# Filler matmuls at the end of the attention loop, and a new place for the sum-of-squares matmuls in the tensor engine's program

A Trainium2 kernel in raw Bass, reviewed for correctness before it was run.

## The reference

~~~python
import math
import jax, jax.numpy as jnp
from jax import lax
import numpy as np
D_MODEL = 1024
BATCH = 1
SEQ = 1024
DEPTH = 1
CHUNK = 64
WINDOW = 128
WIN_CHUNKS = WINDOW // CHUNK
KEY_BLOCK = WIN_CHUNKS * CHUNK
HEAD_DIM = 64
ATTN_WIDTH = D_MODEL // 2
N_Q_HEADS = ATTN_WIDTH // HEAD_DIM
N_KV_HEADS = 2
Q_PER_KV = N_Q_HEADS // N_KV_HEADS
KV_WIDTH = N_KV_HEADS * HEAD_DIM
POOL_WIDTH = D_MODEL - ATTN_WIDTH
POOL_WINDOWS = (2, 4, 8, 16)
N_POOL_GROUPS = len(POOL_WINDOWS)
POOL_GROUP_DIM = POOL_WIDTH // N_POOL_GROUPS
IN_WIDTH = ATTN_WIDTH + 2 * KV_WIDTH + POOL_WIDTH
MIX_WIDTH = ATTN_WIDTH + POOL_WIDTH
D_FF = -(-8 * D_MODEL // (3 * 256)) * 256
N_BUCKETS = 32
MAX_DISTANCE = 128
EPS = 1e-6
NEG_INF = -1e30
N_MOD = 6
kernel_name = "hybrid_swa_sink_pool_block"
def rmsnorm(x, gain):
    xf = x.astype(jnp.float32)
    y = xf * lax.rsqrt(jnp.mean(xf * xf, axis=-1, keepdims=True) + EPS)
    return (y * gain.astype(jnp.float32)).astype(x.dtype)
def t5_bucket(rel):
    nb = N_BUCKETS // 2
    base = (rel > 0).astype(jnp.int32) * nb
    n = jnp.abs(rel)
    max_exact = nb // 2
    nf = jnp.maximum(n, 1).astype(jnp.float32)
    large = max_exact + (jnp.log(nf / max_exact) / math.log(MAX_DISTANCE / max_exact)
                         * (nb - max_exact)).astype(jnp.int32)
    large = jnp.minimum(large, nb - 1)
    return base + jnp.where(n < max_exact, n, large)
def band(xc):
    n_chunks = xc.shape[1]
    pad_rest = ((0, 0),) * (xc.ndim - 2)
    parts = []
    for s in range(WIN_CHUNKS - 1, -1, -1):
        parts.append(jnp.pad(xc[:, :n_chunks - s], ((0, 0), (s, 0)) + pad_rest))
    return jnp.concatenate(parts, axis=2)
def sliding_window_attention(q, k, v, q_gain, k_gain, sinks, rel_bias_table):
    B, S = q.shape[0], q.shape[1]
    n_chunks = S // CHUNK
    q = rmsnorm(q.reshape(B, S, N_Q_HEADS, HEAD_DIM), q_gain)
    k = rmsnorm(k.reshape(B, S, N_KV_HEADS, HEAD_DIM), k_gain)
    v = v.reshape(B, S, N_KV_HEADS, HEAD_DIM)
    qc = q.reshape(B, n_chunks, CHUNK, N_KV_HEADS, Q_PER_KV, HEAD_DIM)
    kb = band(k.reshape(B, n_chunks, CHUNK, N_KV_HEADS, HEAD_DIM))
    vb = band(v.reshape(B, n_chunks, CHUNK, N_KV_HEADS, HEAD_DIM))
    scores = jnp.einsum('bcqkgd,bcpkd->bckgqp', qc, kb,
                        preferred_element_type=jnp.float32) * (HEAD_DIM ** -0.5)
    qi = jnp.arange(CHUNK)[:, None]
    kj = jnp.arange(KEY_BLOCK)[None, :]
    rel = kj - (WIN_CHUNKS - 1) * CHUNK - qi
    bias = rel_bias_table.astype(jnp.float32)[t5_bucket(rel)]
    bias = jnp.transpose(bias, (2, 0, 1)).reshape(N_KV_HEADS, Q_PER_KV, CHUNK, KEY_BLOCK)
    scores = scores + bias[None, None]
    src_chunk = jnp.arange(n_chunks)[:, None] - (WIN_CHUNKS - 1) + jnp.arange(KEY_BLOCK)[None, :] // CHUNK
    valid = src_chunk >= 0
    scores = jnp.where(valid[None, :, None, None, None, :], scores, NEG_INF)
    sink = jnp.broadcast_to(sinks.astype(jnp.float32).reshape(1, 1, N_KV_HEADS, Q_PER_KV, 1, 1),
                            scores.shape[:-1] + (1,))
    probs = jax.nn.softmax(jnp.concatenate([scores, sink], axis=-1), axis=-1)[..., :-1]
    out = jnp.einsum('bckgqp,bcpkd->bcqkgd', probs.astype(vb.dtype), vb)
    return out.reshape(B, S, ATTN_WIDTH)
def multiscale_pool(p, w_pool, pool_scale):
    B, S = p.shape[0], p.shape[1]
    pf = p.reshape(B, S, N_POOL_GROUPS, POOL_GROUP_DIM).astype(jnp.float32)
    cs = jnp.cumsum(pf, axis=1)
    t = jnp.arange(S)
    outs = []
    for g, w in enumerate(POOL_WINDOWS):
        csg = cs[:, :, g]
        lagged = jnp.pad(csg[:, :S - w], ((0, 0), (w, 0), (0, 0)))
        count = jnp.minimum(t + 1, w).astype(jnp.float32)[None, :, None]
        outs.append((csg - lagged) / count - pf[:, :, g])
    mixed = jnp.stack(outs, axis=2).astype(p.dtype)
    y = jnp.einsum('bsgc,gcd->bsgd', mixed, w_pool)
    return y.reshape(B, S, POOL_WIDTH) * pool_scale
def setup_inputs(seed: int = 0) -> dict:
    key = jax.random.key(seed)
    ks = jax.random.split(key, 20)
    f32 = jnp.float32
    nrm = lambda k, shape, s: jax.random.normal(k, shape, f32) * s
    return {
        "x": nrm(ks[0], (BATCH, SEQ, D_MODEL), 1.0),
        "c": nrm(ks[1], (BATCH, D_MODEL), 1.0),
        "w_ada": nrm(ks[2], (DEPTH, D_MODEL, N_MOD * D_MODEL), 0.5 * D_MODEL ** -0.5),
        "b_ada": nrm(ks[3], (DEPTH, N_MOD * D_MODEL), 0.1),
        "norm1_gain": 1.0 + nrm(ks[4], (DEPTH, D_MODEL), 0.05),
        "w_in": nrm(ks[5], (DEPTH, D_MODEL, IN_WIDTH), D_MODEL ** -0.5),
        "q_gain": 1.0 + nrm(ks[6], (DEPTH, HEAD_DIM), 0.05),
        "k_gain": 1.0 + nrm(ks[7], (DEPTH, HEAD_DIM), 0.05),
        "attn_sinks": nrm(ks[8], (DEPTH, N_Q_HEADS), 0.5),
        "rel_bias_table": nrm(ks[9], (N_BUCKETS, N_Q_HEADS), 0.5),
        "w_pool": nrm(ks[10], (DEPTH, N_POOL_GROUPS, POOL_GROUP_DIM, POOL_GROUP_DIM), POOL_GROUP_DIM ** -0.5),
        "pool_scale": 1.0 + nrm(ks[11], (DEPTH, POOL_WIDTH), 0.1),
        "attn_out_gain": 1.0 + nrm(ks[12], (DEPTH, ATTN_WIDTH), 0.05),
        "pool_out_gain": 1.0 + nrm(ks[13], (DEPTH, POOL_WIDTH), 0.05),
        "w_out": nrm(ks[14], (DEPTH, MIX_WIDTH, D_MODEL), MIX_WIDTH ** -0.5),
        "norm2_gain": 1.0 + nrm(ks[15], (DEPTH, D_MODEL), 0.05),
        "w_gate": nrm(ks[16], (DEPTH, D_MODEL, D_FF), D_MODEL ** -0.5),
        "w_up": nrm(ks[17], (DEPTH, D_MODEL, D_FF), D_MODEL ** -0.5),
        "w_down": nrm(ks[18], (DEPTH, D_FF, D_MODEL), D_FF ** -0.5),
    }
def reference(x, c, w_ada, b_ada, norm1_gain, w_in, q_gain, k_gain, attn_sinks, rel_bias_table,
              w_pool, pool_scale, attn_out_gain, pool_out_gain, w_out, norm2_gain,
              w_gate, w_up, w_down):
    c_act = jax.nn.silu(c)
    for layer in range(DEPTH):
        mod = c_act @ w_ada[layer] + b_ada[layer]
        shift1, scale1, gate1, shift2, scale2, gate2 = [m[:, None, :] for m in jnp.split(mod, N_MOD, axis=-1)]
        h = rmsnorm(x, norm1_gain[layer]) * (1.0 + scale1) + shift1
        proj = h @ w_in[layer]
        q = proj[..., :ATTN_WIDTH]
        k = proj[..., ATTN_WIDTH:ATTN_WIDTH + KV_WIDTH]
        v = proj[..., ATTN_WIDTH + KV_WIDTH:ATTN_WIDTH + 2 * KV_WIDTH]
        p = proj[..., ATTN_WIDTH + 2 * KV_WIDTH:]
        attn_out = sliding_window_attention(q, k, v, q_gain[layer], k_gain[layer],
                                            attn_sinks[layer], rel_bias_table)
        pool_out = multiscale_pool(p, w_pool[layer], pool_scale[layer])
        merged = jnp.concatenate([rmsnorm(attn_out, attn_out_gain[layer]),
                                  rmsnorm(pool_out, pool_out_gain[layer])], axis=-1)
        x = x + gate1 * (merged @ w_out[layer])
        h2 = rmsnorm(x, norm2_gain[layer]) * (1.0 + scale2) + shift2
        ffn = (jax.nn.silu(h2 @ w_gate[layer]) * (h2 @ w_up[layer])) @ w_down[layer]
        x = x + gate2 * ffn
    return x
_drawn_inputs = setup_inputs
def setup_inputs(seed=0):
    import zlib
    import numpy as np
    out = dict(_drawn_inputs(seed))
    spreads = {}
    factors = {'norm1_gain': 4.099,
     'q_gain': 8.0,
     'k_gain': 8.0,
     'attn_sinks': 8.0,
     'attn_out_gain': 5.202,
     'pool_out_gain': 5.202,
     'norm2_gain': 4.005}
    for name, (base, spread) in spreads.items():
        noise = np.random.default_rng([zlib.crc32(name.encode()), seed]).standard_normal(out[name].shape)
        drawn = base * np.exp(spread * noise) if base else spread * noise
        out[name] = __import__('jax').numpy.asarray(drawn.astype(out[name].dtype))
    for name, factor in factors.items():
        out[name] = (out[name] * factor).astype(out[name].dtype)
    return out
~~~

## The kernel before

This version passed the check below.

Parts that the change does not touch are left out, as marked.

~~~python
import math
from contextlib import ExitStack
import numpy as np
import concourse.bass as bass
from concourse import mybir
ALU = mybir.AluOpType
ACT = mybir.ActivationFunctionType
AX = mybir.AxisListType
F32 = mybir.dt.float32
F32R = mybir.dt.float32r
P = 128
EPS = 1e-6
NEG = -1e30
CHUNK = 64
HD = 64
NQ = 8
NKV = 2
BUCKETS = 32
MAXDIST = 128
WINDOWS = (2, 4, 8, 16)
HALO = 16
def bucket_onehot():
# ... lines 23 to 35 left out
def build_program(nc, x, c, w_ada, b_ada, norm1_gain, w_in, q_gain, k_gain, attn_sinks, rel_bias_table,
                  w_pool, pool_scale, attn_out_gain, pool_out_gain, w_out, norm2_gain, w_gate, w_up,
                  w_down, identity, onehot, inv_count, out):
    SEQ, D = x.shape[1], x.shape[2]
    NT = SEQ // P
    KT = D // P
    QW = NQ * HD
    KVW = 2 * NKV * HD
    PW = D - QW
    IN = QW + KVW + PW
    NP = len(WINDOWS)
    NPR = NQ // 2
    F = w_gate.shape[2]
    NF = F // P
    NPAIR = NF // 2
    HALF = 512
    NH = D // HALF
    RING = 4
# ... lines 54 to 57 left out
    rel_dram = nc.dram_tensor("rel_scratch", (NQ, CHUNK, 3 * CHUNK), F32, kind="Internal").ap()
    mixed_dram = nc.dram_tensor("mixed_scratch", (NT, P, KT * P), F32, kind="Internal").ap()
    with ExitStack() as ctx:
        def sb(name, shape, dt=F32, at=None):
            return (at or ctx).enter_context(nc.sbuf_tensor(name, shape, dt))
        def sem(name):
            return ctx.enter_context(nc.semaphore(name))
# ... lines 65 to 92 left out
        KB = 1024
        BASE = nc.sbuf_base
        RAW = BASE + 96 * KB
        XIN = RAW + 32 * KB
        MIX = XIN + 16 * KB
        GU = XIN + 32 * KB
# ... lines 99 to 150 left out
        ps = ctx.enter_context(nc.psum_tensor("ps", [P, 8, HALF], F32))
# ... lines 152 to 158 left out
        QG = BA + 6 * KT
        KG = QG + 1
        NV = KG + 1
        SCALE1, SHIFT1, GATE1, SHIFT2, SCALE2, GATE2 = 1, 0, 2, 3, 4, 5
        BG = (GATE1, SCALE2, SHIFT2)
        ADA = (SCALE1, SHIFT1, *BG, GATE2)
        pieces = [(mm, k) for mm in BG for k in range(KT)]
        FOLDS = (3, 5, 5, 5, 5, 1, 0, 0)
        SCALED = ((), (), (), (), (), (0, 1, 2), (3, 4, 5), (6, 7))
        DVE_FIRST = ((0, 2, 4, 6, 7), tuple(range(KT)))
        SUMMED = {2: GATE1, 4: SCALE2, 6: SHIFT2}
# ... lines 170 to 216 left out
        q_chain, kv_chain, p_chain = sem("q_chain"), sem("kv_chain"), sem("p_chain")
        q_evac, kv_evac, p_evac = sem("q_evac"), sem("kv_evac"), sem("p_evac")
        sqqk_done = sem("sqqk_done")
        ssqk_done = sem("ssqk_done")
# ... lines 221 to 338 left out
        def _(act):
# ... lines 340 to 448 left out
            for it in range(NT + 2):
# ... lines 450 to 456 left out
                if it < NT:
                    act.wait_ge(q_chain, it + 1)
                    if it >= 1:
                        act.wait_ge(qkn_done, it)
                    act.activation(qkv[:, 0:QW], bank(2), ACT.Copy).then_inc(q_evac, 1)
                    if it >= 1:
                        act.wait_ge(ssqk_done, it)
                    act.wait_ge(q_evac, it + 1)
                    act.activation(sq_qk[:, 0:NQ, :].rearrange("p h d -> p (h d)"), qkv[:, 0:QW], ACT.Square)
                if 0 <= z:
# ... lines 467 to 619 left out
        def _(pool):
# ... lines 621 to 650 left out
            for it in range(NT + 2):
                a, z = it - 1, it - 2
                if 0 <= a < NT:
# ... lines 654 to 658 left out
                    E = HALO + P
# ... lines 660 to 943 left out
                    for d in range(2):
                        last = dve.tensor_tensor(kn[:, :, d, :], kv,
                                                 rs_qk[:, NQ:].unsqueeze(2).broadcast_to([P, NKV, HD]), ALU.mult)
                    last.then_inc(qkn_done, 1)
                if 0 <= z:
                    dve.wait_ge(sqm_done, z + 1)
                    s = sq_m[:, :, :].rearrange("p (g k) t -> p g k t", g=2)
                    link(dve.tensor_tensor(s[:, :, 0:2, :], s[:, :, 0:2, :], s[:, :, 2:4, :], ALU.add))
                    if z >= 1:
                        dve.wait_ge(ssm_ps, z)
                    dve.tensor_tensor(sq_s[:, :, :], s[:, :, 0, :], s[:, :, 1, :], ALU.add).then_inc(sqs_done, 1)
                if it in SUMMED:
                    take(SUMMED[it], (0, 1))
                    if SUMMED[it] == SCALE2:
                        gain_columns(a2, 2, N2)
                if it < NT:
                    for n in range(sum(FOLDS[:it]), sum(FOLDS[:it + 1])):
                        fold(n)
                    if it < NT - 1:
                        scale_wo(it)
                if it == NT:
                    wo_low(6)
                    wo_low(7)
            def h2_rows(t):
                dve.wait_ge(x2T_done, t + 1)
                for k in range(KT):
                    last = dve.tensor_scalar(xn2[t % 2][:, k * P:(k + 1) * P], ps[:, 4 + k // 4, (k % 4) * P:(k % 4 + 1) * P],
                                             a2[:, k:k + 1], mod_col[:, 3, k:k + 1], ALU.mult, ALU.add)
                last.then_inc(h2_evac, 1)
                dve.wait_ge(h2hi_done, t + 1)
                tok = slice(t * P, (t + 1) * P)
                dve.tensor_tensor(h_lo[:, :, tok], xn2[t % 2][:, :].rearrange("p (k t) -> p k t", k=KT),
                                  h_hi[:, :, tok].bitcast(F32), ALU.subtract).then_inc(h2_done, 1)
            mixed_sum(0, 1)
            for t in range(1, NT):
                if t + 1 < NT:
                    mixed_sum(t + 1, 0)
                mixed_sum(t, 1)
                h2_rows(t - 1)
                if t <= KT // 2:
                    fold_gate2(2 * t - 2)
                    fold_gate2(2 * t - 1)
            h2_rows(NT - 1)
            take_gate2()
            def gated(f, par, q, n, first=False):
                dve.wait_ge(silu_done, 2 * f + n + 1)
                dve.wait_ge(up_chain, 2 * f + n + 1)
                if not first:
                    dve.wait_ge(actlo_done, 2 * f + n)
                dve.tensor_tensor(act_f[:, :], silu_sb[:, :], bank(2 * n + 1), ALU.mult).then_inc(actf_done, 1)
                dve.wait_ge(acthi_done, 2 * f + n + 1)
                tok = slice(n * HALF, (n + 1) * HALF)
                dve.tensor_tensor(act_lo[:, par, q, tok], act_f[:, :], act_hi[:, par, q, tok].bitcast(F32),
                                  ALU.subtract).then_inc(actlo_done, 1)
            def add_down(p):
                for j in range(NT * NH):
                    t, n = j // NH, j % NH
                    dve.wait_ge(down_chain, NT * NH * p + j + 1)
                    xt = x1[:, t, n * HALF:(n + 1) * HALF]
                    dve.tensor_tensor(xt, xt, bank(4 + j % 4), ALU.add).then_inc(down_evac, 1)
            def pair_step(p, par):
                for n in range(2):
                    gated(2 * p, par, 0, n)
                add_down(p - 1)
                for n in range(2):
                    gated(2 * p + 1, par, 1, n)
            gated(0, 0, 0, 0, first=True)
            gated(0, 0, 0, 1)
            gated(1, 0, 1, 0)
            gated(1, 0, 1, 1)
            with dve.Fori(0, (NPAIR - 1) // 2) as j:
                pair_step(2 * j + 1, 1)
                pair_step(2 * j + 2, 0)
            add_down(NPAIR - 1)
        @block.tensor
        def _(pe):
            def mm3(dst, s_hi, s_lo, m_hi, m_lo, start, stop):
                pe.matmul(dst, s_hi, m_hi, start=start, stop=False)
                pe.matmul(dst, s_hi, m_lo, start=False, stop=False)
                return pe.matmul(dst, s_lo, m_hi, start=False, stop=stop)
            def sum_partitions(order, banks):
                pe.wait_ge(ada_used, KT * (order - 1))
                for n, b in enumerate(banks):
                    last = pe.matmul(bank(b), ones[:, :], acc[:, order % 2, n * HALF:(n + 1) * HALF],
                                     start=True, stop=True)
                last.then_inc(red_done, 1)
            def sum_columns(order, b):
                pe.wait_ge(ada_used, KT * (order - 1))
                for k in range(KT):
                    last = pe.matmul(bank(b)[:, k:k + 1], acc[:, order % 2, k * P:(k + 1) * P], ones[:, 0:1],
                                     start=True, stop=True)
                last.then_inc(red_done, 1)
            pe.wait_ge(c_in, 32)
            pe.transpose(bank(3)[:, 0:KT], vrow[0:KT, :], ident[0:KT, 0:KT]).then_inc(c_ps, 1)
            def column_piece(v, b, k, start):
                pe.wait_ge(ada_in[v][k], 16)
                for m in range(KT):
                    pe.matmul(bank(b)[:, m:m + 1], first_view(v, k)[:, m * P:(m + 1) * P], cact[:, 0, k:k + 1],
                              start=start and m == 0, stop=False)
            def column_rest(v, b):
                pe.wait_ge(acc1_done, v + 1)
                for m in range(KT):
                    last = pe.matmul(bank(b)[:, m:m + 1], acc[:, v, m * P:(m + 1) * P], ones[:, 0:1],
                                     start=v == 1 and m == 0, stop=m == KT - 1)
                last.then_inc(red_done, 1)
            def sum_ada(order, banks):
                if ADA[order] == GATE1:
                    sum_partitions(order, banks)
                else:
                    sum_columns(order, banks[0])
            def transpose_x(t, z):
                pe.wait_ge(xn_done, t + 1)
                if t >= 2:
                    pe.wait_ge(h_evac, t)
                if z >= 0:
                    pe.wait_ge(o_evac, 2 * z + 2)
                for k in range(KT):
                    last = pe.transpose(x_transposed(t, k), xn[:, t % 2, k * P:(k + 1) * P], ident[:, :])
                last.then_inc(xT_done, 1)
            pe.wait_ge(cact_done, 1)
            column_piece(0, 4, 1, True)
            column_piece(0, 4, 3, False)
            column_piece(0, 4, 5, False)
            pe.wait_ge(vrow_in, 16 * 9)
            pe.transpose(bank(7)[:, 0:NV], vrow[0:NV, :], ident[0:NV, 0:NV]).then_inc(vcol_ps, 1)
            pe.wait_ge(table_in, 32)
            pe.matmul(bank(6)[0:NQ, 0:3 * CHUNK], table_sb, onehot_sb, start=True, stop=True).then_inc(rel_ps, 1)
            pe.wait_ge(set_pool, 1)
            column_rest(0, 4)
            transpose_x(0, -1)
            def keep_busy(n):
                for _ in range(n):
                    pe.matmul(bank(2)[:, 0:P], ones[:, :], ones[:, :], start=True, stop=True)
            keep_busy(16)
            column_rest(1, 5)
            pe.wait_ge(rel_done, 1)
            transpose_x(1, -1)
            keep_busy(10)
            pe.wait_ge(mod_done, 2)
            def project_first():
                pe.wait_ge(hlo0_first, 1)
                for k in range(KT):
                    if k == KT // 2:
                        pe.wait_ge(hlo_done, 1)
                    pe.wait_ge(wi_lo_done, k + 1)
                    for dst, cols, done in ((bank(2), slice(0, QW), q_chain),
                                            (bank(4)[:, 0:KVW], slice(QW, QW + KVW), kv_chain),
                                            (bank(3), slice(QW + KVW, IN), p_chain)):
                        last = mm3(dst, ht_hi[:, 0, k, :], ht_lo[:, 0, k, :], wi_hi[:, k, cols], wi_lo[:, k, cols],
                                   k == 0, k == KT - 1)
                        if k == KT - 1:
                            last.then_inc(done, 1)
            def project(t, dst, cols, done):
                b = t % 2
                for k in range(KT):
                    last = mm3(dst, ht_hi[:, b, k, :], ht_lo[:, b, k, :], wi_hi[:, k, cols], wi_lo[:, k, cols],
                               k == 0, k == KT - 1)
                last.then_inc(done, 1)
            def transpose_probs(t, ch):
                pe.wait_ge(prob_done, 2 * t + ch + 1)
                for r in range(NPR):
                    last = pe.transpose(bank4(5 + ch)[:, r, :], s_sb[:, ch, r, :], ident[:, :])
                last.then_inc(pt_done, 1)
            def attend(t, ch):
                pe.wait_ge(pt_evac, 2 * t + ch + 1)
                if ch == 0:
                    pe.wait_ge(v_done, t + 1)
                v = v_mix[:, t % 3] if ch == 0 else v_nat[:, t % 2]
                for g in range(NKV):
                    last = pe.matmul(bank(ch)[:, g * 2 * P:(g + 1) * 2 * P], v[:, g].rearrange("p a d -> p (a d)"),
                                     pt_sb[:, ch, 2 * g:2 * g + 2, :].rearrange("p r q -> p (r q)"),
                                     start=True, stop=True)
                last.then_inc(pv_done, 1)
            def pool_linear(t):
                pe.wait_ge(mixp_done, t + 1)
                pe.wait_ge(pT_evac, t + 1)
                pe.wait_ge(wpl_done, 1)
                for g in range(NP):
                    last = pe.matmul(bank4(7)[:, g, :], wpl[:, g, :], mix_p[:, g, :], start=True, stop=True)
                last.then_inc(y_done, 1)
            def sum_squares(t):
                pe.wait_ge(sqs_done, t + 1)
                pe.wait_ge(kv_evac, min(t + 3, NT))
                if t >= 1:
                    pe.wait_ge(ssm_done, t)
                for g in range(2):
                    last = pe.matmul(bank(4)[:, KVW + g:KVW + g + 1], sq_s[:, g, :], ones[:, 0:1], start=True, stop=True)
                last.then_inc(ssm_ps, 1)
            def out_chain(t, part):
                k0 = part * (KT // 2)
                for k in range(k0, k0 + KT // 2):
                    for n in range(NH):
                        tok = slice(t * P, (t + 1) * P)
                        col = slice(n * HALF, (n + 1) * HALF)
                        last = mm3(bank(out_banks(t, part) + n), h_hi[:, k, tok], h_lo[:, k, tok], wo_hi[:, k, col],
                                   wo_lo[:, k, col], k == k0, k == k0 + KT // 2 - 1)
                last.then_inc((oa_chain, op_chain)[part], 1)
            for it in range(NT + 2):
                a, z = it - 1, it - 2
                if it == NT + 1:
                    pe.wait_ge(mlo_done, 1)
                    pe.wait_ge(wo_lo_done, KT // 2)
                    out_chain(0, 0)
                if it == 0:
                    project_first()
                elif it < NT:
                    pe.wait_ge(hlo_done, it + 1)
                    pe.wait_ge(q_evac, it)
                    project(it, bank(2), slice(0, QW), q_chain)
                if 0 <= z:
                    pool_linear(z)
                    transpose_probs(z, 0)
                    transpose_probs(z, 1)
                if 1 <= z < NT - 2:
                    sum_squares(z - 1)
                if 0 <= a < NT:
                    pe.wait_ge(qkn_done, a + 1)
                    if a >= 1:
                        pe.wait_ge(pt_evac, 2 * a - 1)
                    for r in range(NPR):
                        last = pe.transpose(bank4(5)[:, r, :], qn[:, 2 * r:2 * r + 2, :].rearrange("p h d -> p (h d)"),
                                            ident[:, :])
                    last.then_inc(qT_done, 1)
                    pe.wait_ge(p_evac, a + 1)
                    if a >= 1:
                        pe.wait_ge(y_evac, a)
                    for g in range(NP):
                        last = pe.transpose(bank4(7)[:, g, :], p_sb[:, g * P:(g + 1) * P], ident[:, :])
                    last.then_inc(pT_done, 1)
                if it == NT + 1:
                    pe.wait_ge(mlo_done, 2)
                    pe.wait_ge(x1a_done, 1)
                    out_chain(1, 0)
                    sum_squares(z - 1)
                if 0 <= z and it != NT:
                    if it - 1 in SUMMED:
                        pe.wait_ge(mod_done, 2 + it // 2)
                    attend(z, 0)
                if 0 <= a < NT:
                    if a >= 1:
                        pe.wait_ge(pt_evac, 2 * a)
                    for g in range(NKV):
                        last = pe.transpose(bank(6)[:, g * P:(g + 1) * P], kn[:, g].rearrange("p a d -> p (a d)"),
                                            ident[:, :])
                    last.then_inc(kT_done, 1)
                if 0 <= z and it != NT:
                    attend(z, 1)
                if 1 <= it < NT:
                    pe.wait_ge(kv_evac, it)
                    project(it, bank(4)[:, 0:KVW], slice(QW, QW + KVW), kv_chain)
                if 1 <= it < NT - 1:
                    transpose_x(it + 1, z)
                if 0 <= a < NT:
                    pe.wait_ge(qT_evac, a + 1)
                    pe.wait_ge(kT_evac, a + 1)
                    for ch in range(2):
                        for r in range(NPR):
                            own, other = a % 2, (3 - a % 2 if ch == 0 else 2 + a % 2)
                            kk = kT[:, r // 2, own:other + 1:other - own, :]
                            last = pe.matmul(bank4(5 + ch)[:, r, :], qbd[:, r, ch].rearrange("p h q -> p (h q)"),
                                             kk, start=True, stop=True)
                        last.then_inc(score_done, 1)
                if it == NT:
                    attend(z, 0)
                    attend(z, 1)
                    sum_squares(z - 1)
                if 1 <= it < NT:
                    pe.wait_ge(p_evac, it)
                    project(it, bank(3), slice(QW + KVW, IN), p_chain)
                if it in SUMMED:
                    pe.wait_ge(h_evac, min(it + 2, NT))
                    pe.wait_ge(o_evac, 2 * z + 2)
                    sum_ada(it // 2 + 1, (0, 1))
            pe.wait_ge(wo_lo_done, KT)
            pe.wait_ge(x1a_done, 2)
            out_chain(0, 1)
            sum_squares(NT - 1)
            def transpose_x2(t):
                pe.wait_ge(xn2_done, t + 1)
                if t >= 1:
                    pe.wait_ge(h2_evac, t)
                for k in range(KT):
                    last = pe.transpose(ps[:, 4 + k // 4, (k % 4) * P:(k % 4 + 1) * P], xn2[t % 2][:, k * P:(k + 1) * P],
                                        ident[:, :])
                last.then_inc(x2T_done, 1)
            pe.wait_ge(o_evac, 2 * NT)
            for t in range(1, NT):
                if t + 1 < NT:
                    pe.wait_ge(mlo_done, t + 2)
                    if t >= 2:
                        pe.wait_ge(x1a_done, t + 1)
                    out_chain(t + 1, 0)
                pe.wait_ge(x1_done, t)
                out_chain(t, 1)
                if t == 1:
                    pe.wait_ge(ssm_done, NT)
                transpose_x2(t - 1)
                if t == NT - 2:
                    pe.wait_ge(g2_acc_done, 1)
                    for n in range(NH):
                        last = pe.matmul(bank(6 + n), ones[:, :], g2_acc[:, n * HALF:(n + 1) * HALF], start=True, stop=True)
                    last.then_inc(g2_red_done, 1)
            def feature_block(f, b, first=False):
                for n in range(2):
                    tok = slice(n * HALF, (n + 1) * HALF)
                    for s, chain_done in ((0, gate_chain), (1, up_chain)):
                        if n == 0:
                            pe.wait_ge(gu_lo_done, 2 * f + s + 1)
                        if first:
                            pe.wait_ge(h2_done, NT // 2 if n == 0 else NT)
                            pe.wait_ge(x1a_done if n == 0 else x1_done, NT)
                        if not first:
                            pe.wait_ge((silu_done, actf_done)[s], 2 * (f - 1) + n + 1)
                        for k in range(KT):
                            last = mm3(bank(2 * n + s), wgu[b][2 * s][:, k, :], wgu[b][2 * s + 1][:, k, :],
                                       h_hi[:, k, tok], h_lo[:, k, tok], k == 0, k == KT - 1)
                        last.then_inc(chain_done, 1)
                        if first and n == 0 and s == 0:
                            transpose_x2(NT - 1)
            def down(p, par, first=False):
                pe.wait_ge(wd_lo_done, 2 * p + 2)
                for j in range(NT * NH):
                    t, n = j // NH, j % NH
                    if j in (0, NT * NH // 2):
                        pe.wait_ge(actlo_done, 4 * p + (3 if j == 0 else 4))
                    if first and j == 2:
                        pe.wait_ge(g2_done, 1)
                    if not first or j >= 4:
                        pe.wait_ge(down_evac, NT * NH * p + j - 3)
                    for q in range(2):
                        tok = slice(t * P, (t + 1) * P)
                        col = slice(n * HALF, (n + 1) * HALF)
                        last = mm3(bank(4 + j % 4), act_hi[:, par, q, tok], act_lo[:, par, q, tok],
                                   wd_hi[:, q, col], wd_lo[:, q, col], q == 0, q == 1)
                    last.then_inc(down_chain, 1)
            feature_block(0, 0, first=True)
            feature_block(1, 1)
            def pair_step(p, par, first=False):
                feature_block(2 * p, 0)
                down(p - 1, 1 - par, first)
                feature_block(2 * p + 1, 1)
            pair_step(1, 1, first=True)
            pair_step(2, 0)
            with pe.Fori(1, (NPAIR - 1) // 2) as j:
                pair_step(2 * j + 1, 1)
                pair_step(2 * j + 2, 0)
            down(NPAIR - 1, 0)
_INS = ["x", "c", "w_ada", "b_ada", "norm1_gain", "w_in", "q_gain", "k_gain", "attn_sinks", "rel_bias_table",
        "w_pool", "pool_scale", "attn_out_gain", "pool_out_gain", "w_out", "norm2_gain", "w_gate", "w_up", "w_down"]
def kernel(**inputs):
    import concourse.bacc as _bacc
    from concourse.bass_utils import run_bass_kernel_spmd as _run
    nc = _bacc.Bacc("TRN2", target_bir_lowering=False, num_devices=1, dynamic_dma_scratch_size=1024)
    arrays = {f"in_{n}": np.ascontiguousarray(inputs[n]) for n in _INS}
    arrays["in_identity"] = np.eye(P, dtype=np.float32)
    arrays["in_onehot"] = bucket_onehot()
    arrays["in_inv_count"] = first_tile_weights()
    args = [nc.dram_tensor(n, a.shape, mybir.dt.from_np(a.dtype), kind="ExternalInput").ap() for n, a in arrays.items()]
    shape = tuple(inputs["x"].shape)
    args.append(nc.dram_tensor("out", shape, F32, kind="ExternalOutput").ap())
    build_program(nc, *args)
    r = _run(nc, [arrays], core_ids=[0])
    return r.results[0]["out"]
~~~

## The change

The change keeps the tensor engine's clock up through the last two trips of the attention and pooling loop by issuing short runs of `ones` matmuls into the free bank 2 where the engine would otherwise wait. It also moves `sum_squares(z - 1)` from just after the probability transposes to just after the score matmuls. The engine then no longer stops early in a trip for the vector engine's `sq_s`. One condition, `1 <= z < NT - 1`, now covers the steady trips and trip NT.

~~~diff
--- before.py
+++ after.py
@@ -1140,8 +1140,9 @@
                 last.then_inc((oa_chain, op_chain)[part], 1)
             for it in range(NT + 2):
                 a, z = it - 1, it - 2
                 if it == NT + 1:
+                    keep_busy(12)
                     pe.wait_ge(mlo_done, 1)
                     pe.wait_ge(wo_lo_done, KT // 2)
                     out_chain(0, 0)
                 if it == 0:
@@ -1153,10 +1154,11 @@
                 if 0 <= z:
                     pool_linear(z)
                     transpose_probs(z, 0)
                     transpose_probs(z, 1)
-                if 1 <= z < NT - 2:
-                    sum_squares(z - 1)
+                if it == NT:
+                    pe.wait_ge(q_evac, NT)
+                    keep_busy(6)
                 if 0 <= a < NT:
                     pe.wait_ge(qkn_done, a + 1)
                     if a >= 1:
                         pe.wait_ge(pt_evac, 2 * a - 1)
@@ -1192,8 +1194,10 @@
                     pe.wait_ge(kv_evac, it)
                     project(it, bank(4)[:, 0:KVW], slice(QW, QW + KVW), kv_chain)
                 if 1 <= it < NT - 1:
                     transpose_x(it + 1, z)
+                if it == NT:
+                    keep_busy(10)
                 if 0 <= a < NT:
                     pe.wait_ge(qT_evac, a + 1)
                     pe.wait_ge(kT_evac, a + 1)
                     for ch in range(2):
@@ -1205,8 +1209,9 @@
                         last.then_inc(score_done, 1)
                 if it == NT:
                     attend(z, 0)
                     attend(z, 1)
+                if 1 <= z < NT - 1:
                     sum_squares(z - 1)
                 if 1 <= it < NT:
                     pe.wait_ge(p_evac, it)
                     project(it, bank(3), slice(QW + KVW, IN), p_chain)
~~~

## The check

The check is the build for the chip, then a run in the instruction-level simulator with its race detector on. The run must end, and the outputs must be finite and agree with the reference within bounds. The ways it can end:

A. it passes
B. a data race: two accesses to the same memory (SBUF, PSUM or DRAM) that nothing orders, a PSUM bank conflict among them
C. a semaphore race: a wait that different increments can meet, or an increment or clear that is not ordered with a wait and can change what the wait sees
D. deadlock or hang: instructions wait on each other for ever, whether the build finds the cycle, the simulator stops, or the run times out
E. NaN or inf turns up in an output or on the way
F. wrong values: finite, but they differ from the reference by more than the check allows
G. a read of memory that was never written or still holds another tile's data, or an access out of bounds
H. the build refuses the kernel: no space, an operand or instruction that the hardware rules do not allow, or a check of the builder such as low-precision accumulation
I. the chip stops the program with an error

## The review, before the run

Sizes: NT = 8, KT = 8, QW = 512, KVW = 256. Only the tensor engine's program changes.

**Filler matmuls.** `keep_busy` writes `bank(2)[:, 0:P]`. Bank 2 holds the q projection, which ScalarE reads under `q_evac`. At it = 8 the new `pe.wait_ge(q_evac, NT)` asks for 8, the full number of increments, so the last q tile has left. Nothing shown reads bank 2 before `out_chain`. The runs of 10 and 12 follow on the same engine, and `out_chain` restarts its banks with `start=True`. The parent already ran `keep_busy` straight into `project_first` on this bank. Safe.

**Counts.** The old calls were t = 0..4 at it = 3..7, 5 at it = 8, 6 at it = 9 and 7 after the loop. The new condition gives z = 1..6, so t = 0..5 at it = 3..8, then 6 and 7 as before. `ssm_ps` still gets eight increments in order. Safe.

**Deadlock.** VectorE's `sqs` for z waits `ssm_ps >= z`, late in its trip and after `qkn_done`. The new call sits behind the waits on `o_evac`, `xn_done`, `qT_evac` and `kT_evac`, among others. A loop needs one of the waits that come before the call to be met only after the same trip's `ssm_ps` wait. At it = 8 the parent already ran the sum after the scores and `attend`, which rules out `qT_evac`, `kT_evac` and `pt_evac`. That leaves, among others, `o_evac`, `xn_done` and `h_evac` at it = 3..6, whose producers are left out. A small risk remains.

**Bank 4, the least trusted place.** The kv projection writes `bank(4)[:, 0:KVW]`, and `sum_squares` writes columns 256 and 257 of the same bank. Its guard is unchanged: `pe.wait_ge(kv_evac, min(t + 3, NT))`.

With t = it - 3 this asks for `kv_evac >= it`. In the old place, before `project(it, bank(4)...)`, that meant every kv tile issued so far had been evacuated. In the new place the projection for tile `it` has already been issued, so the guard needs it + 1.

Take it = 5. `project(5, bank(4))` waits for 5 and writes tile 5, and `kv_chain` reaches 6. The evacuating engine then reads bank 4. `sum_squares(2)` waits for `kv_evac >= 5`, which already held before the projection, so the wait does nothing. At it = 3..7 PE can write the bank while tile `it` is being read. At it = 8 the minimum is 8, which is enough.

Could other waits order it? `qT_evac` and `kT_evac` answer transposes issued before the kv projection, so an engine following PE's order evacuates them first. `o_evac` and `h_evac` also concern earlier work. `sqs_done >= it - 2` comes from VectorE's previous trip. None visibly implies the evacuation of kv tile `it`.

A second cover is lost. The old order put `ssm_done` before each later kv projection. Now the only wait right before `project(it, bank(4))` is on `kv_evac`, and nothing checked so far shows that the reader of columns 256 and 257 from the previous trip has left that bank.

The bytes are disjoint, but the Trainium skill's PSUM page says that two engines in one bank and quadrant collide even on disjoint columns, and that the guard must be by bank. The parent's `kv_evac` wait in `sum_squares` has no other purpose, which suggests that bank-level conflicts matter to this check.

**Values.** `start=True` in `sum_squares` clears written-bits, not data, and the kv chain is complete by then. The parent already read column 256 after column 257's start. No new uninitialised read, shape or dtype appears.

**Other orderings lost.** `attend`, the pool transposes and the projections keep their own explicit waits (`hlo_done`, `y_evac`, `p_evac`, `kv_evac`). SBUF reuse of `sq_s` is still held by `ssm_ps`.

The pass case rests on a byte-level detector, or on a hidden engine order that evacuates kv before `kT`.

A 0.30, B 0.56, C 0.02, D 0.07, E 0.01, F 0.02, G 0.01, H 0.01, I 0.00
Forecast: B

## The result

The version failed with a data race.

~~~text
PsumBankConflict: PSUM bank conflict (core 0): PE WRITE(ps) and the earlier Activation READ(ps) both use PSUM bank 4, partitions 0-31, and nothing orders them: the earlier instruction is Activation instruction #139 and engine PE is only synchronized with Activation instructions through #136. Two engines may not access one 2048-byte PSUM bank within the same 32-partition quadrant at the same time, reads included and whether or not their bytes overlap (here partitions 0-127 on Activation and 0-127 on PE): the bank is one single-ported RAM per partition and the hardware does not arbitrate. On trn2 the NEFF runs to completion and NRT reports TRAINIUM_NC_ERROR_TYPE_PSUM_COLLISION (NRT_EXEC_COMPLETED_WITH_ERR, code 1004), a colliding read can return corrupted data and a colliding Activation or DVE write is mostly dropped; measured for every pairing of a PE write, an Activation read or write and a DVE read or write in one block, clean across quadrants and across banks. Order the two with a semaphore wait, or put them on different banks. (neuron-cc's scheduler fences such pairs, in a pass concourse does not run; Tile serializes the accesses to each PSUM bank.)
Prior Instruction I-572 : ACT Activation wait:S[v_done]>=3 out=[dt.float32@qkv_60_set+512:[[768, 128], [1, 256]]] in=[dt.float32@ps_set+2048:[[4096, 128], [1, 256]], 0, 1, 0] func=ActivationFunctionType.Copy  update:S[kv_evac]++1
Current Instruction I-3294 :  PE Matmult wait:S[kv_evac]>=3 out=[dt.float32@ps_set+2304:[[4096, 128], [1, 1]]] in=[dt.float32@ones_set:[[128, 128], [1, 1]], dt.float32@sq_s_91_set:[[256, 128], [1, 128]]] start_tensor_calc=True stop_tensor_calc=True tile_size=(128, 128) tile_position=(0, 0) 
~~~

## The repair

A later version passed the same check. Against the failing version:

~~~diff
--- before.py
+++ after.py
@@ -1184,18 +1184,20 @@
                 if 0 <= a < NT:
                     if a >= 1:
                         pe.wait_ge(pt_evac, 2 * a)
                     for g in range(NKV):
                         last = pe.transpose(bank(6)[:, g * P:(g + 1) * P], kn[:, g].rearrange("p a d -> p (a d)"),
                                             ident[:, :])
                     last.then_inc(kT_done, 1)
                 if 0 <= z and it != NT:
                     attend(z, 1)
+                if 1 <= z < NT - 2:
+                    sum_squares(z - 1)
                 if 1 <= it < NT:
                     pe.wait_ge(kv_evac, it)
                     project(it, bank(4)[:, 0:KVW], slice(QW, QW + KVW), kv_chain)
                 if 1 <= it < NT - 1:
                     transpose_x(it + 1, z)
                 if it == NT:
                     keep_busy(10)
                 if 0 <= a < NT:
                     pe.wait_ge(qT_evac, a + 1)
@@ -1204,19 +1206,18 @@
                         for r in range(NPR):
                             own, other = a % 2, (3 - a % 2 if ch == 0 else 2 + a % 2)
                             kk = kT[:, r // 2, own:other + 1:other - own, :]
                             last = pe.matmul(bank4(5 + ch)[:, r, :], qbd[:, r, ch].rearrange("p h q -> p (h q)"),
                                              kk, start=True, stop=True)
                         last.then_inc(score_done, 1)
                 if it == NT:
                     attend(z, 0)
                     attend(z, 1)
-                if 1 <= z < NT - 1:
                     sum_squares(z - 1)
                 if 1 <= it < NT:
                     pe.wait_ge(p_evac, it)
                     project(it, bank(3), slice(QW + KVW, IN), p_chain)
                 if it in SUMMED:
                     pe.wait_ge(h_evac, min(it + 2, NT))
                     pe.wait_ge(o_evac, 2 * z + 2)
                     sum_ada(it // 2 + 1, (0, 1))
             pe.wait_ge(wo_lo_done, KT)
~~~

## Which parts matter

Each of these was run through the same check:

- only the part of the repair at lines 1193 to 1193 (from `if 1 <= it < NT:`) of the failing version: failed with a data race, as before
- only the part of the repair at lines 1213 to 1213 (from `if 1 <= z < NT - 1:`) of the failing version: deadlocked ("DeadlockException: Deadlock detected! / simulate(): machine quiescent with 45 timeline(s) still parked — deadlock: /   core 0 I-1359: parked on SemWait { wait: SyncWait { sync_type: semaphore, id: 170, ant_name: Some("ssx_done"), wait_mode: sem_ge_imm, wait_value: Some(6), wait_reg: None }, receive_overhead_ns: 35 }")

## Why

The fault is the new position of `sum_squares(z - 1)` under `if 1 <= z < NT - 1:`. It now follows `project(it, bank(4)[:, 0:KVW], slice(QW, QW + KVW), kv_chain)` in the same trip, while its guard `pe.wait_ge(kv_evac, min(t + 3, NT))` is unchanged.

The message can be counted out. A bank is 512 fp32 elements, so `ps_set+2048` is the start of bank 4. `ps_set+2304` is column 256 of that bank, where `sum_squares` writes its g = 0 result. The PE matmul waits for `kv_evac >= 3`, so t = 0, z = 1 and it = 3.

Before that matmul, PE has issued the kv projections of tiles 0 to 3: `project_first` and then `project` in trips 1, 2 and 3. The wait for 3 covers the evacuations of tiles 0, 1 and 2. It was already asked for by `pe.wait_ge(kv_evac, it)` just before the projection of tile 3, so the second wait adds nothing.

The Activation instruction in the message copies 256 columns of bank 4 into `qkv` at offset 512 and then increments `kv_evac`. It lies past the instructions PE is synchronized with, so it is not one of the first three evacuations. PE has not yet issued the projection of tile 4. The read is therefore the evacuation of tile 3, and PE writes column 256 of the same bank while nothing orders it after that read. The columns are disjoint, but the check works by bank and quadrant.

The same arithmetic holds in trips 3 to 7. In trip 8 no kv projection is issued and the guard asks for 8, so that call is not exposed to this conflict.

The repair is one move made of two parts. The inserted `if 1 <= z < NT - 2:` with `sum_squares(z - 1)` runs the sums for t = 0 to 4 before the kv projection of the trip. There `kv_evac >= it` means that every kv tile issued so far has been read out. The deleted `if 1 <= z < NT - 1:` leaves the later call under `if it == NT:`, which gives t = 5 as in the parent.

The runs show that both parts are needed. With the insertion alone, the unsafe call still stands after the projection, and the data race remains. With the deletion alone, the sums for t = 0 to 4 are gone and the program deadlocks.

A circle that accounts for a deadlock can be traced in the printed code. VectorE, in its step for z = 1, must pass `dve.wait_ge(ssm_ps, z)` and needs one increment. The first `sum_squares` left in PE's program is in trip 8. Before it, in trip 5, PE waits for `qkn_done >= 5`. VectorE gives the fifth increment in the step for a = 3, which comes after the z = 1 wait, if its loop is numbered as PE's is. So VectorE waits for PE and PE waits for VectorE. The tool names a wait on `ssx_done`, whose lines are left out, so how that wait joins the circle is not shown.

The repair cures the fault: the guard keeps its value and regains its meaning. The three `keep_busy` runs and `pe.wait_ge(q_evac, NT)` have nothing to do with it, since they remain in the version that passed. Raising the guard to `min(t + 4, NT)` in the failing place would cover tile `it`; this was not run, and it would not answer the question in the next paragraph.

The evidence does not settle whether the failing order also left the reader of columns 256 and 257 unordered with the next kv projection. That reader is left out, and the run stopped at the earlier conflict.

## On a chip

It can do harm on a chip when the two accesses overlap in time: the run can end with the collision status 1004, and the copy of the kv tile can read wrong data, near the edge of the overlap even without the error. This rests on the Trainium skill's PSUM page, which reports the collision for a TensorE write against a ScalarE read even on disjoint columns of one bank and quadrant, and on the tool's message.

## The review in hindsight

The review was right in letter and cause. The deciding step was "In the new place the projection for tile `it` has already been issued, so the guard needs it + 1." It compared the unchanged wait value with the number of kv tiles issued at the new position, then worked it = 5 through and found that the wait "already held before the projection". It gave the range it = 3..7, and the run stopped at the first trip of that range, with `kv_evac >= 3`.

It also tested whether other waits could order the pair and wrote "None visibly implies the evacuation of kv tile `it`". The run confirms this: nothing orders the two. Two reservations, "a byte-level detector" and "a hidden engine order that evacuates kv before `kT`", kept 0.30 on a pass. The check's own list names a PSUM bank conflict, which spoke against the first. The lines that could close the second are left out, so that caution was fair.

The suspected second gap, the reader of columns 256 and 257, was neither confirmed nor refuted by the run.

## What to carry to other kernels

When a call is moved past an instruction that hands out more work, recount every wait inside it: a threshold that meant "all issued so far" before the move can mean "all but the last" after it. Guard PSUM by bank and quadrant, because a matmul into spare columns can collide with another engine's read of other columns in the same bank. A move is a deletion and an insertion: here the insertion alone left the race, and the deletion alone starved a waiter and deadlocked.
